# Reordering the seven block products of the second FFN matmul, with the Pool operand sums, residual loads and spill DMAs rescheduled to suit

A Trainium2 kernel in Tile, reviewed for correctness before it was run.

## The reference

~~~python
import math
import jax, jax.numpy as jnp
from jax import lax
import numpy as np
D_MODEL = 1024
BATCH = 1
SEQ = 1024
DEPTH = 1
DEC_BATCH = 8
DEC_SEQ = 8
PAST_LEN = 8192
PAGE_SIZE = 128
D_FF = 2816
POOL_WINDOWS = (2, 4, 8, 16)
N_POOL_GROUPS = 4
POOL_WIDTH = D_MODEL
POOL_GROUP = POOL_WIDTH // N_POOL_GROUPS
POOL_HIST = 16 - 1
SSD_EXPAND = 2
D_INNER = SSD_EXPAND * D_MODEL
SSD_HEAD_DIM = 64
N_SSD_HEADS = D_INNER // SSD_HEAD_DIM
N_SSD_GROUPS = 4
HEADS_PER_GROUP = N_SSD_HEADS // N_SSD_GROUPS
D_STATE = 128
CONV_WIDTH = 4
BC_DIM = N_SSD_GROUPS * D_STATE
CONV_DIM = D_INNER + 2 * BC_DIM
CHUNK = 128
N_BRANCHES = 2
IN_PROJ_DIM = POOL_WIDTH + D_INNER + CONV_DIM + N_SSD_HEADS + N_BRANCHES * D_MODEL
EPS = 1e-6
kernel_name = 'hybrid_pool_ssd_macaron_step'
def rmsnorm(x, g):
    xf = x.astype(jnp.float32)
    y = xf * lax.rsqrt(jnp.mean(xf * xf, axis=-1, keepdims=True) + EPS)
    return (y * g.astype(jnp.float32)).astype(x.dtype)
def swiglu(x, w_in, w_out):
    gu = x @ w_in
    g, u = gu[..., :D_FF], gu[..., D_FF:]
    return (jax.nn.silu(g) * u) @ w_out
def pool_mix(u_ext, T, out_pos0, w_group, scale):
    Bsz = u_ext.shape[0]
    f32 = jnp.float32
    uf = u_ext.astype(f32)
    cs = jnp.concatenate([jnp.zeros((Bsz, 1, POOL_WIDTH), f32), jnp.cumsum(uf, axis=1)], axis=1)
    pos = out_pos0 + jnp.arange(T)
    means = []
    for gi, w in enumerate(POOL_WINDOWS):
        c0, c1 = gi * POOL_GROUP, (gi + 1) * POOL_GROUP
        s = cs[:, POOL_HIST + 1:, c0:c1] - cs[:, POOL_HIST + 1 - w:POOL_HIST + 1 - w + T, c0:c1]
        cnt = jnp.minimum(pos + 1, w).astype(f32)
        means.append(s / cnt[None, :, None])
    d = jnp.concatenate(means, axis=-1) - uf[:, POOL_HIST:]
    d = d.astype(u_ext.dtype).reshape(Bsz, T, N_POOL_GROUPS, POOL_GROUP)
    y = jnp.einsum('btgc,gcd->btgd', d, w_group).reshape(Bsz, T, POOL_WIDTH)
    return y * scale
def causal_conv(xbc, hist, w, b):
    T = xbc.shape[1]
    xp = jnp.concatenate([hist, xbc], axis=1)
    y = b + xp[:, 0:T] * w[0]
    for k in range(1, CONV_WIDTH):
        y = y + xp[:, k:k + T] * w[k]
    return jax.nn.silu(y), xp[:, -(CONV_WIDTH - 1):]
def ssd_scan(x, dt, A, bm, cm, h0):
    f32 = jnp.float32
    Bsz, T = x.shape[0], x.shape[1]
    L = min(CHUNK, T)
    pad = (-T) % L
    if pad:
        padf = lambda a: jnp.pad(a, [(0, 0), (0, pad)] + [(0, 0)] * (a.ndim - 2))
        x, dt, bm, cm = padf(x), padf(dt), padf(bm), padf(cm)
    Tp = T + pad
    nc = Tp // L
    G, R, P, N = N_SSD_GROUPS, HEADS_PER_GROUP, SSD_HEAD_DIM, D_STATE
    xr = x.astype(f32).reshape(Bsz, nc, L, G, R, P)
    dtr = dt.astype(f32).reshape(Bsz, nc, L, G, R)
    br = bm.astype(f32).reshape(Bsz, nc, L, G, N)
    cr = cm.astype(f32).reshape(Bsz, nc, L, G, N)
    a_cs = jnp.cumsum(dtr * A.reshape(G, R), axis=2)
    xdt = xr * dtr[..., None]
    acs_t = jnp.moveaxis(a_cs, 2, -1)
    causal = jnp.tril(jnp.ones((L, L), dtype=bool))
    seg = jnp.where(causal, acs_t[..., :, None] - acs_t[..., None, :], -jnp.inf)
    decay = jnp.exp(seg)
    cb = jnp.einsum('bclgn,bcsgn->bcgls', cr, br)
    y_diag = jnp.einsum('bcgrls,bcsgrp->bclgrp', cb[:, :, :, None] * decay, xdt)
    decay_end = jnp.exp(a_cs[:, :, -1:] - a_cs)
    st = jnp.einsum('bclgn,bclgr,bclgrp->bcgrpn', br, decay_end, xdt)
    chunk_decay = jnp.exp(a_cs[:, :, -1])
    def step(h, inp):
        s_c, d_c = inp
        return h * d_c[..., None, None] + s_c, h
    h_last, h_prev = lax.scan(step, h0.astype(f32).reshape(Bsz, G, R, P, N),
                              (jnp.moveaxis(st, 1, 0), jnp.moveaxis(chunk_decay, 1, 0)))
    h_prev = jnp.moveaxis(h_prev, 0, 1)
    y_off = jnp.einsum('bclgn,bcgrpn,bclgr->bclgrp', cr, h_prev, jnp.exp(a_cs))
    y = (y_diag + y_off).reshape(Bsz, Tp, N_SSD_HEADS, P)[:, :T]
    return y, h_last.reshape(Bsz, N_SSD_HEADS, P, N)
def token_mixing(hn, pool_hist, out_pos0, conv_hist, ssm_h0, w_in, pool_w_group, pool_scale,
                 pool_w_out, conv_w, conv_b, dt_bias, a_log, d_skip, ssd_norm, ssd_w_out, w_o):
    f32 = jnp.float32
    Bsz, T, _ = hn.shape
    proj = hn @ w_in
    s1 = POOL_WIDTH
    s2 = s1 + D_INNER
    s3 = s2 + CONV_DIM
    s4 = s3 + N_SSD_HEADS
    u, z, xbc, dt_raw, gate_logits = (proj[..., :s1], proj[..., s1:s2], proj[..., s2:s3],
                                      proj[..., s3:s4], proj[..., s4:])
    u_ext = jnp.concatenate([pool_hist.astype(u.dtype), u], axis=1)
    branch_pool = pool_mix(u_ext, T, out_pos0, pool_w_group, pool_scale) @ pool_w_out
    new_pool = u_ext[:, -POOL_HIST:]
    xbc_c, new_conv = causal_conv(xbc, conv_hist.astype(xbc.dtype), conv_w, conv_b)
    xs = xbc_c[..., :D_INNER].reshape(Bsz, T, N_SSD_HEADS, SSD_HEAD_DIM)
    bm = xbc_c[..., D_INNER:D_INNER + BC_DIM].reshape(Bsz, T, N_SSD_GROUPS, D_STATE)
    cm = xbc_c[..., D_INNER + BC_DIM:].reshape(Bsz, T, N_SSD_GROUPS, D_STATE)
    dt = jax.nn.softplus(dt_raw.astype(f32) + dt_bias.astype(f32))
    A = -jnp.exp(a_log.astype(f32))
    y, new_ssm = ssd_scan(xs, dt, A, bm, cm, ssm_h0)
    y = y + d_skip.astype(f32)[:, None] * xs.astype(f32)
    yg = (y.reshape(Bsz, T, D_INNER) * jax.nn.silu(z.astype(f32)))
    yg = yg.reshape(Bsz, T, N_SSD_GROUPS, D_INNER // N_SSD_GROUPS)
    yg = yg * lax.rsqrt(jnp.mean(yg * yg, axis=-1, keepdims=True) + EPS)
    y = (yg.reshape(Bsz, T, D_INNER) * ssd_norm.astype(f32)).astype(hn.dtype)
    branch_ssd = y @ ssd_w_out
    gates = jax.nn.sigmoid(gate_logits.astype(f32)).reshape(Bsz, T, N_BRANCHES, D_MODEL)
    merged = (gates[:, :, 0] * branch_pool.astype(f32) + gates[:, :, 1] * branch_ssd.astype(f32)).astype(hn.dtype)
    return merged @ w_o, new_pool, new_conv, new_ssm
def setup_inputs(seed: int = 0) -> dict:
    key = jax.random.key(seed)
    ks = iter(jax.random.split(key, 32))
    nrm = lambda shape, scale: scale * jax.random.normal(next(ks), shape, jnp.float32)
    gain = lambda shape: 1.0 + nrm(shape, 0.05)
    Lr = DEPTH
    x_prompt = nrm((BATCH, SEQ, D_MODEL), 1.0)
    x_sample = nrm((DEC_BATCH, DEC_SEQ, D_MODEL), 1.0)
    state_pool = nrm((Lr, DEC_BATCH, POOL_HIST, POOL_WIDTH), 1.0)
    state_conv = nrm((Lr, DEC_BATCH, CONV_WIDTH - 1, CONV_DIM), 1.0)
    state_ssm = nrm((Lr, DEC_BATCH, N_SSD_HEADS, SSD_HEAD_DIM, D_STATE), 0.5)
    norm_ffn1 = gain((Lr, D_MODEL))
    ffn1_w_in = nrm((Lr, D_MODEL, 2 * D_FF), D_MODEL ** -0.5)
    ffn1_w_out = nrm((Lr, D_FF, D_MODEL), D_FF ** -0.5)
    norm_mix = gain((Lr, D_MODEL))
    w_in = nrm((Lr, D_MODEL, IN_PROJ_DIM), D_MODEL ** -0.5)
    pool_w_group = nrm((Lr, N_POOL_GROUPS, POOL_GROUP, POOL_GROUP), POOL_GROUP ** -0.5)
    pool_scale = gain((Lr, POOL_WIDTH))
    pool_w_out = nrm((Lr, POOL_WIDTH, D_MODEL), POOL_WIDTH ** -0.5)
    conv_w = nrm((Lr, CONV_WIDTH, CONV_DIM), CONV_WIDTH ** -0.5)
    conv_b = nrm((Lr, CONV_DIM), 0.02)
    dt0 = jnp.exp(jax.random.uniform(next(ks), (Lr, N_SSD_HEADS), jnp.float32,
                                     minval=math.log(1e-3), maxval=math.log(1e-1)))
    dt_bias = dt0 + jnp.log(-jnp.expm1(-dt0))
    a_log = jnp.log(jax.random.uniform(next(ks), (Lr, N_SSD_HEADS), jnp.float32, minval=1.0, maxval=16.0))
    d_skip = gain((Lr, N_SSD_HEADS))
    ssd_norm = gain((Lr, D_INNER))
    ssd_w_out = nrm((Lr, D_INNER, D_MODEL), D_INNER ** -0.5)
    w_o = nrm((Lr, D_MODEL, D_MODEL), D_MODEL ** -0.5)
    norm_ffn2 = gain((Lr, D_MODEL))
    ffn2_w_in = nrm((Lr, D_MODEL, 2 * D_FF), D_MODEL ** -0.5)
    ffn2_w_out = nrm((Lr, D_FF, D_MODEL), D_FF ** -0.5)
    norm_final = gain((D_MODEL,))
    return {'x_prompt': x_prompt, 'x_sample': x_sample, 'state_pool': state_pool,
            'state_conv': state_conv, 'state_ssm': state_ssm, 'norm_ffn1': norm_ffn1,
            'ffn1_w_in': ffn1_w_in, 'ffn1_w_out': ffn1_w_out, 'norm_mix': norm_mix, 'w_in': w_in,
            'pool_w_group': pool_w_group, 'pool_scale': pool_scale, 'pool_w_out': pool_w_out,
            'conv_w': conv_w, 'conv_b': conv_b, 'dt_bias': dt_bias, 'a_log': a_log,
            'd_skip': d_skip, 'ssd_norm': ssd_norm, 'ssd_w_out': ssd_w_out, 'w_o': w_o,
            'norm_ffn2': norm_ffn2, 'ffn2_w_in': ffn2_w_in, 'ffn2_w_out': ffn2_w_out,
            'norm_final': norm_final}
def reference(x_prompt, x_sample, state_pool, state_conv, state_ssm, norm_ffn1, ffn1_w_in,
              ffn1_w_out, norm_mix, w_in, pool_w_group, pool_scale, pool_w_out, conv_w, conv_b,
              dt_bias, a_log, d_skip, ssd_norm, ssd_w_out, w_o, norm_ffn2, ffn2_w_in,
              ffn2_w_out, norm_final):
    def layer(x, pool_hist, out_pos0, conv_hist, h0, l):
        x = x + 0.5 * swiglu(rmsnorm(x, norm_ffn1[l]), ffn1_w_in[l], ffn1_w_out[l])
        mix, new_pool, new_conv, new_ssm = token_mixing(
            rmsnorm(x, norm_mix[l]), pool_hist, out_pos0, conv_hist, h0, w_in[l], pool_w_group[l],
            pool_scale[l], pool_w_out[l], conv_w[l], conv_b[l], dt_bias[l], a_log[l], d_skip[l],
            ssd_norm[l], ssd_w_out[l], w_o[l])
        x = x + mix
        x = x + 0.5 * swiglu(rmsnorm(x, norm_ffn2[l]), ffn2_w_in[l], ffn2_w_out[l])
        return x, new_pool, new_conv, new_ssm
    xp, xs = x_prompt, x_sample
    pp, cp, sp, ps, cs, ss = [], [], [], [], [], []
    for l in range(DEPTH):
        xp, a, b, c = layer(xp, jnp.zeros((BATCH, POOL_HIST, POOL_WIDTH), xp.dtype), 0,
                            jnp.zeros((BATCH, CONV_WIDTH - 1, CONV_DIM), xp.dtype),
                            jnp.zeros((BATCH, N_SSD_HEADS, SSD_HEAD_DIM, D_STATE), jnp.float32), l)
        pp.append(a); cp.append(b); sp.append(c)
        xs, d, e, f = layer(xs, state_pool[l], PAST_LEN, state_conv[l], state_ssm[l], l)
        ps.append(d); cs.append(e); ss.append(f)
    y_prompt = rmsnorm(xp, norm_final)
    y_sample = rmsnorm(xs, norm_final)
    return (y_prompt, y_sample, jnp.stack(pp), jnp.stack(cp), jnp.stack(sp),
            jnp.stack(ps), jnp.stack(cs), jnp.stack(ss))
_drawn_inputs = setup_inputs
def setup_inputs(seed=0):
    import zlib
    import numpy as np
    out = dict(_drawn_inputs(seed))
    spreads = {}
    factors = {'pool_scale': 2.941, 'd_skip': 22.967, 'norm_ffn2': 3.301, 'ssd_norm': 2.734}
    for name, (base, spread) in spreads.items():
        noise = np.random.default_rng([zlib.crc32(name.encode()), seed]).standard_normal(out[name].shape)
        drawn = base * np.exp(spread * noise) if base else spread * noise
        out[name] = __import__('jax').numpy.asarray(drawn.astype(out[name].dtype))
    for name, factor in factors.items():
        out[name] = (out[name] * factor).astype(out[name].dtype)
    return out
~~~

## The kernel before

This version passed the check below.

Parts that the change does not touch are left out, as marked.

~~~python
from contextlib import ExitStack
import concourse.bass as bass
import concourse.tile as tile
from concourse import mybir
from concourse.masks import make_identity
from concourse._compat import with_exitstack
F32 = mybir.dt.float32
F32R = mybir.dt.float32r
I32 = mybir.dt.int32
AF = mybir.ActivationFunctionType
ALU = mybir.AluOpType
P = 128
D = 1024
KD = D // P
FF = 2816
NFF = FF // P
SEQ = 1024
NB, NT = 8, 8
NS = NB * NT
EPS = 1e-6
HIST = 15
CH = 128
NH, NG, HPG, HD, DS = 32, 4, 8, 64, 128
CONVD = 3072
OFF_U, OFF_Z, OFF_X, OFF_B, OFF_C = 0, 1024, 3072, 5120, 5632
OFF_DT, OFF_G0, OFF_G1 = 6144, 6176, 7200
HALVES = (0, 1)
NTOK = (512, 576)
PIECES = (((0, 512),), ((0, 288), (288, 576)), ((0, 256),), ((256, 576),))
HALF_OF = (0, 1, 1, 1)
NPAIR = (256, 288)
N_ACT, N_PAIR, N_BIG, N_PD = 42, 8, 3, 4
N_RAW, N_W = 6, 3
N_FX, N_S, N_PDF = 17, 4, 6
N_PLAIN, N_APART = (3, 2), 1
N_GATE = (6, 4)
PRODUCTS = (("1", 0), ("2", 1), ("6", 0), ("5", 2), ("7", 0), ("3", 2), ("4", 0))
N_FP = 4
STEP = (5.0, 3.8)
STEP_S = 1.0
POST, RIPE = 1.0, 3.0
GP = (1.5, 1.2)
HN_AT, HN_PACE = 3.0, 2.0
MP = 2.0
R_WAIT0 = 3.5
R_WAIT = 0.5
F_Y = 0.5
X1_AT = 4.0
T_AT, T_PACE = 2.0, 1.5
TURN_AT, CONST_AT = 60.0, 40.0
HP, HP_ST, HP_EV, HP_SC = 40, 0, 60, 80
SETS = (((0,), (1,), (2,), (3,)), ((0, 1), (2,), (3,)))
PART_AT, PART_W, PART_PACE = 20.0, 4.0, 3.0
NKK, NQ, NA = NFF // 2, 272, 32
ORDER2 = "2517436"
BLOCKS2 = {"1": ((0, 0), (1, 1)), "2": ((0, 1), (1, 1)), "3": ((0, 0),), "4": ((1, 1),), "5": ((0, 0), (1, 0)),
           "6": ((0, 1), (0, 0)), "7": ((1, 0), (1, 1))}
MINUS2 = "67"
INTO2 = {"1": ((0, 0, 1), (1, 1, 1)), "2": ((1, 0, 1), (1, 1, -1)), "3": ((0, 1, 1), (1, 1, 1)),
         "4": ((0, 0, 1), (1, 0, 1)), "5": ((0, 0, -1), (0, 1, 1)), "6": ((1, 1, 1),), "7": ((0, 0, 1),)}
IN_PAIRS = "214"
LO_POOL = "36"
X_AT, X_PACE = 5.0, 2.2
SUM_PACE = 1.5
@with_exitstack
def tile_hybrid_pool_ssd_macaron(
    ctx: ExitStack,
    tc: tile.TileContext,
    x_prompt, x_sample, state_pool, state_conv, state_ssm,
    norm_ffn1, ffn1_w_in, ffn1_w_out, norm_mix, w_in, pool_w_group, pool_scale, pool_w_out,
    conv_w, conv_b, dt_bias, a_log, d_skip, ssd_norm, ssd_w_out, w_o,
    norm_ffn2, ffn2_w_in, ffn2_w_out, norm_final,
    c_tri, c_strict, c_tri_s, c_strict_s, c_bsel, c_invcnt,
    y_prompt, y_sample, new_pool_p, new_conv_p, new_ssm_p, new_pool_s, new_conv_s, new_ssm_s,
):
    nc = tc.nc
    V, S, T, G = nc.vector, nc.scalar, nc.tensor, nc.gpsimd
    dma = nc.sync.dma_start
    cp = ctx.enter_context(tc.tile_pool(name="const", bufs=1))
    sp = ctx.enter_context(tc.tile_pool(name="work", bufs=2))
    dp = ctx.enter_context(tc.tile_pool(name="dram", bufs=1, space=bass.MemoryType.DRAM))
# ... lines 82 to 85 left out
    def act(shape=(P, 576), dt=F32, name="a"):
        return sp.tile(list(shape), dt, tag="act", bufs=N_ACT, name=nm(name))
    def pair(n, name="hl"):
        t = sp.tile([P, 2, 576], F32R, tag="pair", bufs=N_PAIR, name=nm(name))
        return t[:, 0, :n], t[:, 1, :n], t
    stage = {}
    def open_stage(name, npd):
        st = ExitStack()
        stage["p"] = st.enter_context(tc.tile_pool(name=name, bufs=2))
        stage["ps"] = st.enter_context(tc.tile_pool(name=name + "_psum", bufs=8, space=bass.MemoryType.PSUM))
        stage["npd"], stage["name"] = npd, name
        return st
    def big(dt=F32, name="b"):
        return stage["p"].tile([P, 4, 576], dt, tag="big", bufs=N_BIG, name=nm(name))
    def small(shape, name="s", bufs=2, dt=F32, pool=None):
        return (pool or stage["p"]).tile(list(shape), dt, tag=name, bufs=bufs, name=nm(name))
    def fx(dt=F32, name="x"):
        if stage["name"] == "mix":
            return act((P, 576), dt, name)
        return stage["p"].tile([P, 592], dt, tag="fx", bufs=N_FX, name=nm(name))
    def psum(tag="ps", name="ps"):
        npd = stage["npd"]
        return stage["ps"].tile([P, 512], F32, tag=tag, bufs=npd if tag == "pd" else 8 - npd, name=nm(name))
# ... lines 109 to 132 left out
    def finish(c):
        while not c.done:
            c.step()
    def tick():
        while chains:
            c = min(chains, key=lambda q: q.due)
            if c.due > pe[0]:
# ... lines 140 to 147 left out
    def const(shape, src, name):
        t = cp.tile(list(shape), F32, tag=name, name=name)
        nc.scalar.dma_start(t, src)
        return t
    ident = cp.tile([P, P], F32, tag="ident", name="ident")
    make_identity(nc, ident)
    ones = cp.tile([P, P], F32, tag="ones", name="ones")
    G.memset(ones, 1.0)
    mhalf = cp.tile([P, 8], F32, tag="mhalf", name="mhalf")
# ... lines 157 to 172 left out
    cols = cp.tile([P, nr], F32, tag="cols", name="cols")
# ... lines 174 to 184 left out
    tri = cp.tile([P, P], F32, tag="tri", name="tri")
    strict = cp.tile([P, P], F32, tag="strict", name="strict")
    tri_s = cp.tile([NS, NS], F32, tag="tri_s", name="tri_s")
    strict_s = cp.tile([NS, NS], F32, tag="strict_s", name="strict_s")
    bsel = cp.tile([NS, NB], F32, tag="bsel", name="bsel")
    bsel3 = cp.tile([96, 4], F32, tag="bsel3", name="bsel3")
    invcnt = cp.tile([P, 16], F32, tag="invcnt", name="invcnt")
    dtb = cp.tile([NH, 1], F32, tag="dtb", name="dtb")
    Abc = cp.tile([P, NH], F32, tag="Abc", name="Abc")
    Dcol = cp.tile([P, 16], F32, tag="Dcol", name="Dcol")
# ... lines 195 to 214 left out
    xspill = [[dp.tile([P, NTOK[h]], F32, tag=f"xs{h}_{m}", name=f"xspill{h}_{m}") for m in range(KD)] for h in HALVES]
    accd = [[dp.tile([P, NTOK[h]], F32, tag=f"ac{h}_{m}", name=f"accd{h}_{m}") for m in range(KD)] for h in HALVES]
    acs_d = [dp.tile([4, NH, CH], F32, tag=f"acsd{h}", name=f"acsd{h}") for h in HALVES]
    acs_sd = dp.tile([NH, NS], F32, tag="acssd", name="acssd")
    cd_sd = dp.tile([NH, NB], F32, tag="cdsd", name="cdsd")
    dtd_sd = dp.tile([NS, NH], F32, tag="dtdsd", name="dtdsd")
    def spill(name, n):
        return [[dp.tile([P, NTOK[h]], F32, tag=f"{name}{h}_{k}", name=f"{name}{h}_{k}") for k in range(n)] for h in HALVES]
    convd, zd, gd, dhd, dld = (spill(*a) for a in (("cv", 24), ("zd", 16), ("gd", 16), ("dh", KD), ("dl", KD)))
    xnd = [dp.tile([P, NTOK[0]], F32, tag=f"xn{k}", name=f"xnd{k}") for k in range(KD)]
    dtp = [dp.tile([P, 576], F32, tag=f"dtp{h}", name=f"dtp{h}") for h in HALVES]
# ... lines 226 to 228 left out
    def load_w(w, k0, nk, c0, ncol=P, behind=None, keep=False):
        if (k0, c0) in ahead:
            return ahead.pop((k0, c0))
        if (w.tensor.name, k0, c0) in parted:
            nth[0] += 1
            out = []
            for t, src in zip(("wh", "wl"), parted[w.tensor.name, k0, c0]):
                if nth[0] % 2:
                    o = sp.tile([P, 4 * P], F32, tag="wraw", bufs=N_RAW, name=nm(t)).bitcast(F32R)
                else:
                    o = sp.tile([P, 4 * P], F32R, tag=t, bufs=N_W, name=nm(t))
# ... lines 240 to 243 left out
        raw, wh, wl = (sp.tile([P, 4 * P], d, tag=t, bufs=n, name=nm(t))[:, : nk * ncol]
# ... lines 245 to 252 left out
        if keep:
            to = [dp.tile([P, nk * P], F32, tag=nm("part"), name=nm("part")) for _ in range(2)]
# ... lines 255 to 259 left out
    def part(w, chunks, wait=PART_W, pace=PART_PACE):
        for k0, nk, c0 in chunks:
# ... lines 262 to 267 left out
            to = [dp.tile([P, nk * P], F32, tag=nm("part"), name=nm("part")) for _ in range(2)]
            dma(to[0], a.bitcast(F32))
            dma(to[1], t)
            parted[w.tensor.name, k0, c0] = to
            yield pace
    def products(out, Wh, Wl, kk, cs, xs, k, nk):
        for ps_, (W, lo_) in enumerate(((Wh, False), (Wh, True), (Wl, False))):
            for (h, fh, fl), pts in zip(xs, out):
                X = (fl if lo_ else fh)[k]
                for pt, (a, b) in zip(pts, PIECES[h]):
                    mm(pt[:, : b - a], W[:, kk, cs], X[:, a:b],
                       start=(k == 0 and ps_ == 0), stop=(k == nk - 1 and ps_ == 2))
    def banks(xs, tag, name):
        return [[psum(tag, name) for _ in PIECES[x[0]]] for x in xs]
    def dense(w, rk0, nk, c0, xs, tag="pd", name="pd", keep=False):
        out = banks(xs, tag, name)
        for kb in range(0, nk, 4):
            n4 = min(4, nk - kb)
            wh, wl = load_w(w, rk0 + kb, n4, c0, keep=keep and xs[0][0] == 0)
            for kk in range(n4):
                products(out, wh, wl, kk, slice(0, P), xs, kb + kk, nk)
                tick()
        return out
# ... lines 291 to 308 left out
    def rstd(tiles, h, count, out, pace=1.0):
        N = NTOK[h]
        nch = 4 + h
        s = act((P, N), name="ssq")
        for i, x in enumerate(tiles):
# ... lines 314 to 319 left out
            if i % 2:
                yield pace
        yield 2.0 * max(pace, 0.75)
        pt = psum("ps", "pss")
        for c in range(nch):
# ... lines 325 to 352 left out
    def wino_weights(w, ka, kb, nk, ca, cb, raws=None):
# ... lines 354 to 356 left out
        def add(a, b, op, name):
            t = stage["p"].tile([P, 4 * P], F32, tag="wsum", bufs=N_S, name=nm(name))[:, : nk * P]
# ... lines 359 to 361 left out
        def parts(a):
            wh, wl = (sp.tile([P, 4 * P], F32R, tag=t, bufs=N_W, name=nm(t))[:, : nk * P] for t in ("wh", "wl"))
# ... lines 364 to 368 left out
        yield parts(a12)
        s1 = add(a21, a22, ALU.add, "s1")
        s2 = add(s1, a11, ALU.subtract, "s2")
        yield parts(s2)
        yield parts(s1)
        s3 = add(a11, a21, ALU.subtract, "s3")
        yield parts(s3)
# ... lines 376 to 378 left out
    def wino_raw(w, ka, kb, nk, ca, cb):
        out = []
        for k0, c0 in ((ka, ca), (kb, ca), (ka, cb), (kb, cb)):
            raw = sp.tile([P, 4 * P], F32, tag="wraw", bufs=N_RAW, name=nm("wraw"))[:, : nk * P]
# ... lines 383 to 385 left out
    def wino(weights, nk, xs, after, beside=True):
        banks = [[None] * 3 for _ in xs]
        for (p, b), (wh, wl) in zip(PRODUCTS, weights):
            for i, (h, X) in enumerate(xs):
# ... lines 390 to 394 left out
                if h == 0 and beside:
                    both = banks[i][b].rearrange("p (a b) -> p a b", a=2)
                    for k in range(nk):
                        x = X[p][k]
                        mm(both, wh[:, k, :], x, start=new and k == 0, stop=False, free=True)
                        mm(out, wl[:, k, :], x[:, 0, :], start=False, stop=k == nk - 1, free=True)
                    after(p, i, banks[i])
# ... lines 402 to 408 left out
                tick()
    def combine(h, xn, hi, lo, hl, X, pace):
        n = NPAIR[h]
        f, s_ = slice(0, n), slice(n, 2 * n)
# ... lines 413 to 418 left out
        def put(src, p, a=None, b=None):
            both = None
            if a is None:
                t = act((P, 576), F32R, "X")
                a, b = t[:, f], t[:, s_]
                both = t[:, : 2 * n].rearrange("p (a b) -> p a b", a=2)
            S.activation(a, src, AF.Copy)
            V.tensor_tensor(b, src, a.bitcast(F32), op=ALU.subtract)
            X[p].append((a, b) if h else both)
        for i in range(4):
            a, b = xn[i], xn[4 + i]
# ... lines 430 to 433 left out
            put(a[:, s_], "5")
            yield pace
            sub(a[:, f], t2, a[:, f])
            sub(b[:, f], b[:, f], t2)
            put(a[:, f], "7")
            yield pace
        yield None
        for i in range(4):
            put(xn[4 + i][:, f], "4", hi[i][:, s_], lo[i][:, s_])
            if h == 0:
                X["4"][i] = hl[i][:, :, s_]
            yield pace
    def ffn_in(wi, ff, xs):
        out = {}
        def after0(p, i, bk):
            A, B, C = bk
# ... lines 450 to 458 left out
            if p == "2":
                V.tensor_tensor(g[:, : 2 * n], B, t[:, : 2 * n], op=ALU.add)
                halves(g[:, f], g)
                if len(xs) > 1:
                    S.activation(g[:, f], g[:, f], AF.Silu)
            elif p == "6":
                S.copy(v[:, : 2 * n], A)
                if len(xs) == 1:
                    tc.keep_in_program_order(S.activation(g[:, f], g[:, f], AF.Silu))
            elif p == "5":
# ... lines 469 to 482 left out
        def after(p, i, bk):
# ... lines 484 to 487 left out
            A, B, C = (b[:, :n] if b is not None else None for b in bk)
# ... lines 489 to 512 left out
    def ffn_in_plain(wi, ff, x):
# ... lines 514 to 516 left out
        for kb in (0, 4):
            ws = [load_w(wi, kb, 4, c0 + ff * P) for c0 in (0, FF)]
            for kk in range(4):
                for pts, (wh, wl) in zip((pg, pu), ws):
                    products([pts], wh, wl, kk, slice(0, P), [x], kb + kk, KD)
                    tick()
        func(g, pg, h, AF.Silu)
# ... lines 524 to 528 left out
    def produced(ff, h, g, spilled=False):
        made[ff, h] = None if spilled else g
        kk, odd = divmod(ff, 2)
        if odd:
            if h == 1:
                dma(xq["5"][kk], g[:, NA : NA + 2 * NQ])
        elif h == 0:
            dma(xq["2"][kk][:, :512], g[:, :512])
        else:
            dma(xq["2"][kk][:, 512 : 512 + NA], g[:, :NA])
        if odd and all((2 * kk + i, q) in made for i in range(2) for q in HALVES):
            summing.append(start(sums(kk), SUM_PACE))
    def sums(kk):
        t = {}
        for i in range(2):
            for h in HALVES:
                g = made.pop((2 * kk + i, h))
                if g is None:
                    g = fx(name="gr")
                    dma(g[:, : NTOK[h]], hdram[h][2 * kk + i])
                    yield 2.0
                t[i, h] = g
        e0, e1, o0, o1 = t[0, 0], t[0, 1], t[1, 0], t[1, 1]
        a, s, b0, b1, n = slice(0, 512), slice(512, 512 + NA), slice(NA, NA + 512), slice(NA + 512, 2 * NA + 512), 2 * NQ
        def both(p, out, x0, x1, y, op):
            G.tensor_tensor(out[:, a], x0[:, a], y[:, b0], op=op)
            G.tensor_tensor(out[:, s], x1[:, :NA], y[:, b1], op=op)
            dma(xq[p][kk], out[:, :n])
        both("6", fx(name="s6"), e0, e1, e1, ALU.add)
        yield SUM_PACE
        both("7", fx(name="s7"), o0, o1, o1, ALU.add)
        yield SUM_PACE
        both("1", fx(name="s1"), e0, e1, o1, ALU.add)
        yield SUM_PACE
        G.tensor_tensor(o0[:, a], o0[:, a], e0[:, a], op=ALU.subtract)
        G.tensor_tensor(o0[:, s], o1[:, :NA], e1[:, :NA], op=ALU.subtract)
        dma(xq["4"][kk], o0[:, :n])
        yield SUM_PACE
        G.tensor_tensor(e1[:, NA : NA + n], e1[:, NA : NA + n], o1[:, NA : NA + n], op=ALU.subtract)
        dma(xq["3"][kk], e1[:, NA : NA + n])
    def operands(prep, plain):
        X, behind = [{}, {}], []
        for h in HALVES:
            finish(prep[h][0])
            x = prep[h][1][0]
            gen = combine(h, x[3], x[1], x[2], x[4], X[h], T_PACE)
            def first(gen):
                for p in gen:
                    if p is None:
                        return
                    yield p
            c = start(first(gen), T_AT)
            plain(x[:3])
            behind.append(start(rest(c, gen)))
        for c in behind:
            finish(c)
        return X
    def ffn(wi, wo, prep, after, half=None, side=None):
        def plain(x):
            for ff in range(N_PLAIN[x[0]]):
                ffn_in_plain(wi, ff, x)
        X = operands(prep, plain)
# ... lines 591 to 602 left out
    def second_weights(wo, p, kp, n2, m0):
        raws = []
        for x, y in BLOCKS2[p]:
            raw = sp.tile([P, 4 * P], F32, tag="wraw", bufs=N_RAW, name=nm("wraw"))[:, : n2 * 2 * P]
            c0 = (4 * y + m0) * P
            dma(raw.rearrange("p (k c) -> p k c", c=2 * P),
                wo.rearrange("(k t p) c -> p t k c", t=2, p=P)[:, x, kp : kp + n2, c0 : c0 + 2 * P])
            raws.append(raw)
        with tc.high_priority(hp[0]):
            if len(raws) > 1:
                s = stage["p"].tile([P, 4 * P], F32, tag="wsum", bufs=N_S, name=nm("ws"))[:, : n2 * 2 * P]
# ... lines 614 to 616 left out
            wh, wl = (sp.tile([P, 4 * P], F32R, tag=t, bufs=N_W, name=nm(t))[:, : n2 * 2 * P] for t in ("wh", "wl"))
# ... lines 618 to 620 left out
    def second(wo, after, half):
        X, C = {p: [] for p in ORDER2}, {}
        n = 2 * NQ
        def fetch_x(p, kks, pace):
            for kk in kks:
                if p in IN_PAIRS and kk < N_PAIR:
                    a, t, _ = pair(576, "hp")
                    t = t.bitcast(F32)
                else:
                    t, a = act((P, 576), F32, "hr"), act((P, 576), F32R, "hh")
                dma(t[:, :n], xq[p][kk])
                S.activation(a[:, :n], t[:, :n], AF.Identity)
                (G if p in LO_POOL else V).tensor_tensor(t[:, :n].bitcast(F32R), t[:, :n], a[:, :n].bitcast(F32), op=ALU.subtract)
                X[p].append((a, t.bitcast(F32R)))
                yield pace
        def residual(ms):
            for m in ms:
                for h in HALVES:
                    C[m, h] = fx(name="x")
                    dma(C[m, h][:, : NTOK[h]], xspill[h][m])
                yield 1.0
        def add(pt, m, side, c, sign):
            if side:
                to = [(1, NA + NQ * c, 0, NQ)]
            else:
                to = [(0, 0, 0, NQ)] if c == 0 else [(0, NQ, 0, NQ - NA), (1, 0, NQ - NA, NA)]
            for h, at, of, w in to:
                o = C[m, h][:, at : at + w]
                V.scalar_tensor_tensor(o, pt[:, of : of + w], 0.5 * sign, o, op0=ALU.mult, op1=ALU.add)
        finish(start(fetch_x(ORDER2[0], range(NKK - 1), 0.0)))
        ahead = start(fetch_x(ORDER2[0], range(NKK - 1, NKK), 0.0))
        for at, p in enumerate(ORDER2):
            finish(ahead)
            if at + 1 < len(ORDER2):
                last = at + 2 == len(ORDER2)
                ahead = start(fetch_x(ORDER2[at + 1], range(NKK), 1.6 if last else X_PACE), 14.0 if last else X_AT)
            for m0 in (0, 2):
                pts = [[psum("pd", "po") for _ in range(2)] for _ in range(2)]
                for kp in range(0, NKK, 2):
                    n2 = min(2, NKK - kp)
                    W2 = second_weights(wo, p, kp, n2, m0)
                    for j in range(2):
                        for k in range(n2):
                            xh, xl = X[p][kp + k]
                            for i, (w, x) in enumerate(((0, xh), (0, xl), (1, xh))):
                                for c in range(2):
                                    mm(pts[j][c][:, :NQ], W2[w][:, k, j * P : (j + 1) * P], x[:, c * NQ : (c + 1) * NQ],
                                       start=kp + k == 0 and i == 0, stop=kp + k == NKK - 1 and i == 2)
                            tick()
                    if at == 0 and kp == 2:
                        while summing:
                            finish(summing.pop())
                        res = start(residual(range(4, KD) if m0 == 0 else range(4)))
                if at == 0:
                    finish(res)
                with tc.high_priority(HP_EV):
                    for j in range(2):
                        for c in range(2):
                            for y, side, sign in INTO2[p]:
                                add(pts[j][c], 4 * y + m0 + j, side, c, sign)
            if p == "4":
                after(0, [C[m, 0] for m in range(KD)])
            if p == "3" and half:
                half(1, [C[m, 1] for m in range(KD)])
        after(1, [C[m, 1] for m in range(KD)])
    def rest(c, gen):
        finish(c)
        yield from gen
    xq = {p: [dp.tile([P, 2 * NQ], F32, tag=f"xq{p}_{k}", name=f"xq{p}_{k}") for k in range(NKK)] for p in ORDER2}
    hdram = [[dp.tile([P, NTOK[h]], F32, tag=f"hd{h}_{k}", name=f"hd{h}_{k}") for k in range(NFF)] for h in HALVES]
    def blocks_of(h):
        bl = [(x_prompt[0, (4 * h + i) * P : (4 * h + i + 1) * P, :], i * P, P) for i in range(4)]
        if h == 1:
            bl.append((x_sample.rearrange("b t d -> (b t) d"), 512, NS))
        return bl
    def load_x(h, out):
        N = NTOK[h]
        blocks = blocks_of(h)
        nb = len(blocks)
        ss = small((P, 4, 5), "xss", 2)
        if h == 1:
# ... lines 702 to 732 left out
        for k in range(KD):
            pt = psum("ps", "ptx")
            for i in range(4):
                mm(pt[:, i * P : (i + 1) * P], raws[i][k // 4][:, (k % 4) * P : (k % 4 + 1) * P], dg[i])
            x = fx(name="xn") if k >= 4 else act((P, 576), name="xn")
            a, b, both = (act((P, 576), F32R, "hi"), act((P, 576), F32R, "lo"), None) if h else pair(576)
            g = cols[:, i_g1 + k : i_g1 + k + 1]
            S.activation(x[:, :512], pt, AF.Copy, scale=g)
            V.tensor_scalar_mul(a[:, :512], pt, g)
            if h == 1:
                ps_ = pq[:, k * NS : (k + 1) * NS]
                S.activation(x[:, 512:N], ps_, AF.Copy, scale=g)
                V.tensor_scalar_mul(a[:, 512:N], ps_, g)
            (G if k % 2 else V).tensor_tensor(b[:, :N], x[:, :N], a[:, :N].bitcast(F32), op=ALU.subtract)
            hi[k], lo[k], xn[k], hl[k] = a, b, x, both
            yield 0.9
        out.append((h, hi, lo, xn, hl))
    def turn_x(h):
        for q in range(2):
            x = [fx(name="xr") for _ in range(4)]
            for src, c0, c in blocks_of(h):
                t = fx(name="xin2")
                dma(t[:c, :512], src[:, q * 512 : (q + 1) * 512])
                yield 4.0
                pt = psum("ps", "ptr")
                for k in range(4):
                    tr(pt[:, k * P : k * P + c], t[:c, k * P : (k + 1) * P], ident[:c, :c])
                for k in range(4):
                    (V.tensor_copy if k % 2 else S.copy)(x[k][:, c0 : c0 + c], pt[:, k * P : k * P + c])
                yield 2.0
            for k in range(4):
                dma(xspill[h][q * 4 + k], x[k][:, : NTOK[h]])
    def norm_parts(xt, h, gi, out, pace=1.0, away=None):
        N = NTOK[h]
        rr = []
        yield from rstd([t[:, :N] for t in xt], h, D, rr, pace)
        hi, lo, xn, hl = [], [], [], []
        for k in range(KD):
            x = fx(name="xn") if k >= 4 and not away else act((P, 576), name="xn")
            a, b, both = (act((P, 576), F32R, "hi"), act((P, 576), F32R, "lo"), None) if h else pair(576)
            V.scalar_tensor_tensor(x[:, :N], xt[k][:, :N], cols[:, gi + k : gi + k + 1], rr[0], op0=ALU.mult, op1=ALU.mult)
            split(x[:, :N], a[:, :N], b[:, :N])
            hi.append(a)
            lo.append(b)
            xn.append(x)
            hl.append(both)
            if away:
                dma(away[k], x[:, :N])
            yield pace
        out.append((h, hi, lo, xn, hl))
    wi1 = ffn1_w_in[0]
    prep1m = [None, None]
    def after1(h, xt):
        o = []
        if h == 0:
            prep1m[0] = start(norm_parts(xt, 0, i_gm, o, HN_PACE, xnd), HN_AT), o
        for m in range(KD):
            dma(xspill[h][m], xt[m][:, : NTOK[h]])
        if h == 1:
            finish(prep1m[0][0])
            _, hi, lo, _, hl = prep1m[0][1][0]
            xn = [fx(name="xn") if k >= 4 else act((P, 576), name="xn") for k in range(KD)]
            for k in (0, 4, 1, 5, 2, 6, 3, 7):
                dma(xn[k][:, : NTOK[0]], xnd[k])
            prep1m[0][1][0] = (0, hi, lo, xn, hl)
            prep1m[1] = start(norm_parts(xt, 1, i_gm, o, 1.2), 0.5), o
    def mix_dt(h, xs):
        N = NTOK[h]
        nch = 4 + h
        n = nch * NH
        pd = dense(W, 0, KD, OFF_DT, xs, name="pdt")[0]
        dfm = fx(name="dfm")[:NH, :N]
        for pt, (a, b) in zip(pd, PIECES[h]):
            S.activation(dfm[:, a:b], pt[:NH, : b - a], AF.Identity, bias=dtb)
        def chain():
            yield 8
            pt = psum("ps", "pdtT")
            t1, t2, all_ = (fx(name="dt") for _ in range(3))
# ... lines 811 to 870 left out
    uhist = cp.tile([P, KD, HIST], F32, tag="uhist", name="uhist")
    chist = cp.tile([P, 24, 3], F32, tag="chist", name="chist")
    W = w_in[0]
    BASE = {"c": OFF_X, "u": OFF_U, "z": OFF_Z, "g": OFF_G0}
    BEFORE = {"c": 3, "u": HIST, "z": 0, "g": 0}
# ... lines 876 to 886 left out
    def post_conv(h, ct, raw, new):
        N = NTOK[h]
# ... lines 889 to 909 left out
    def post_u(h, k, raw, smp):
        N = NTOK[h]
# ... lines 912 to 914 left out
        sh, q = 1, 0
        while sh < w:
            nx = fx(name="us")
            V.tensor_tensor(nx[:, 2 * sh - 1 : HIST + 512], cur[:, 2 * sh - 1 : HIST + 512],
# ... lines 919 to 955 left out
    def done(kind, i, h, raw):
        H, N = BEFORE[kind], NTOK[h]
        if kind in "zg":
            post((post_z if kind == "z" else post_gate)(h, i, raw[:, :N]))
            return
        keep = (chist if kind == "c" else uhist)[:, i, :]
        if h == 0:
            G.memset(raw[:, :H], 0.0)
            G.tensor_copy(keep, raw[:, 512 : 512 + H])
        else:
            G.tensor_copy(raw[:, :H], keep)
        new = raw[:, H + 512 : H + 576].rearrange("p (b t) -> p b t", t=NT)
        smp = None
# ... lines 969 to 974 left out
        else:
            if h == 1:
                smp = hists.pop(("u", i))
                G.tensor_copy(smp[0][:, :, HIST:], new)
            post(post_u(h, i, raw, smp))
# ... lines 980 to 984 left out
    def state_out(kind, i, rows_):
        n = rows_.shape[1]
        def put():
# ... lines 988 to 996 left out
            yield POST
            if len(got) < 2:
                return
            segs = ((0, P, 16 + i % 4), (P, P, 20 + i % 4)) if i >= 16 else ((0, 2 * P, i // 2 * 2),)
# ... lines 1001 to 1008 left out
    def proj_pair(kind, ia, ib, xs):
        H, c0 = BEFORE[kind], BASE[kind]
        out = {}
        hurry[0] = True
        while len(work) > 4:
            poster[0].step()
        hurry[0] = False
# ... lines 1016 to 1027 left out
        def after(p, i, bk):
# ... lines 1029 to 1031 left out
            if p == "1":
                new = act if len(xs) == 1 else fx
                out[i] = {"a": new(name="ra"), "b": new(name="rb")}
            o = out[i]
            a, b = o["a"], o["b"]
            af, as_, bf, bs = a[:, H : H + n], a[:, H + n : H + 2 * n], b[:, H : H + n], b[:, H + n : H + 2 * n]
            A, B, C = bk
# ... lines 1039 to 1044 left out
        def leave(p, h, n, o, af, as_, bf, bs, *bk):
            A, B, C = (x[:, :n] if x is not None else None for x in bk)
# ... lines 1047 to 1061 left out
    def in_proj(prep):
# ... lines 1063 to 1071 left out
        X = operands(prep, plain)
        both = [(h, X[h]) for h in HALVES]
        last = [False]
        def worker():
            while work or not last[0]:
                if work and (last[0] or hurry[0] or work[0][0] <= pe[0]):
                    yield from work.pop(0)[1]
                else:
                    yield 1.0
# ... lines 1081 to 1083 left out
        for i in range(N_GATE[0], 16, 2):
            proj_pair("g", i, i + 1, both)
        for g in range(NG):
            for kind, ia, ib in (("c", 16 + g, 20 + g), ("c", 4 * g, 4 * g + 1), ("c", 4 * g + 2, 4 * g + 3),
                                 ("u", 2 * g, 2 * g + 1), ("z", 4 * g, 4 * g + 1), ("z", 4 * g + 2, 4 * g + 3)):
                proj_pair(kind, ia, ib, both)
        ahead_d = [{}, {}]
        for h, k in ((0, 0), (0, 1), (1, 0), (1, 1), (0, 2), (0, 3)):
            ahead_d[h][k] = load_d(h, k)
        for i in range(N_GATE[1], N_GATE[0], 2):
            proj_pair("g", i, i + 1, both[1:])
        last[0] = True
        for c_ in dts + [split_so, c]:
# ... lines 1097 to 1131 left out
    def reload(h):
        t = []
        for m in range(KD):
            x_ = act((P, NTOK[h]), name="xr")
            dma(x_, xspill[h][m])
            t.append(x_)
        return t
    def pool_branch():
# ... lines 1140 to 1147 left out
        for gi in range(4):
            if gi < 3:
                fetch_d(gi + 1)
            wh, wl = load_w(wg[gi], 0, 2, 0, 2 * P)
            xs = [(h, *zip(*(d[h].pop(k) for k in (2 * gi, 2 * gi + 1)))) for h in HALVES]
            for j in range(2):
                m = gi * 2 + j
# ... lines 1155 to 1166 left out
        for m in range(KD):
# ... lines 1168 to 1172 left out
            for kb in (0, 4):
                wh, wl = load_w(pool_w_out[0], kb, 4, m * P)
                for h in HALVES:
                    for kk in range(4):
                        products([out[h]], wh, wl, kk, slice(0, P), [(h, *f[h])], kb + kk, KD)
                        tick()
            for h in HALVES:
# ... lines 1180 to 1209 left out
    def ssd_a(h, g, c, Bf, Cf, xs4, dts, h0s):
        dt, acs, dtd, cd, cdp = dts
        smp = c == 4
        L = NS if smp else CH
# ... lines 1214 to 1272 left out
    UNITS = [(pr, bh) for bh in range(2) for pr in range(4)]
# ... lines 1274 to 1278 left out
    def ssd_b(h, g, c, a, hold, Cf, y4, dts, h0s):
# ... lines 1280 to 1286 left out
        if smp:
# ... lines 1288 to 1297 left out
            for i, (pr, bh) in enumerate(units):
                if i + 3 < len(units):
                    h0s[i + 3] = load_state(g, units[i + 3])
                hTs[pr], h0 = turn(h0s[i]), h0s.pop(i)
                gp = g * 4 + pr
                for b in range(4):
# ... lines 1304 to 1392 left out
    def gating(h, g, y4, zs, out):
        N = NTOK[h]
# ... lines 1395 to 1398 left out
        yield from rstd([y4[:, j, :N] for j in range(4)], h, 512, rr, GP[0])
        while h * NG + g - 2 >= freed[0]:
            yield 1.0
        yh, yl = [], []
# ... lines 1403 to 1412 left out
    def fetch(h, g):
        N = NTOK[h]
# ... lines 1415 to 1436 left out
    def scan():
# ... lines 1438 to 1440 left out
        for i, (h, g) in enumerate(todo):
            if (h, g) == (0, 1):
                dts.append(fetch_dts(1))
            nxt = fetch(*todo[i + 1]) if i + 1 < len(todo) else None
            yn, zs = [], []
            yield from ssd_group(h, g, *cur, dts[h], zs)
# ... lines 1447 to 1450 left out
    def scanned(h, g):
        while (h, g) not in gated:
            cs.step()
        finish(gated[h, g][0])
# ... lines 1455 to 1458 left out
    def ssd_out(h, gs, acc):
        yn = ynorm(h, gs)
        for m in range(KD):
            pb = dense(ssd_w_out[0], gs[0] * 4, 4 * len(gs), m * P, [yn], name="pso")[0]
            if gs[0] == 0:
                acc[m] = act((P, NTOK[h]), name="acc2")
            with tc.high_priority(HP_EV):
                for pt, (a, b) in zip(pb, PIECES[h]):
                    if gs[0] == 0:
                        S.copy(acc[m][:, a:b], pt[:, : b - a])
                    else:
                        V.tensor_tensor(acc[m][:, a:b], acc[m][:, a:b], pt[:, : b - a], op=ALU.add)
        freed[0] += len(gs)
    def merge(h, gs, acc):
        N = NTOK[h]
# ... lines 1474 to 1487 left out
        for m in range(KD):
            pb = dense(ssd_w_out[0], gs[0] * 4, 4 * len(gs), m * P, [yn], name="pso")[0]
            while merged[0] <= m:
                ch.step()
            a_, b_ = act((P, N), F32R, "mh"), act((P, N), F32R, "ml")
# ... lines 1493 to 1498 left out
            ml.append(b_)
        freed[0] += len(gs)
        return mh, ml
    def out_proj(h, mh, ml):
        N = NTOK[h]
        out = []
        for ms in ((0, 1),) + tuple((m,) for m in range(2, KD)):
            po = [banks([(h,)], "pd", "pwo")[0] for _ in ms]
            xs = []
            for m in ms:
                x_ = act((P, N), name="x2")
                dma(x_, xspill[h][m])
                xs.append(x_)
            for kb in (0, 4):
                for m, pts in zip(ms, po):
                    wh, wl = load_w(w_o[0], kb, 4, m * P)
                    for kk in range(4):
                        products([pts], wh, wl, kk, slice(0, P), [(h, mh, ml)], kb + kk, KD)
                        tick()
            for m, pts, x_ in zip(ms, po, xs):
                with tc.high_priority(HP_EV):
                    for pt, (a, b) in zip(pts, PIECES[h]):
                        V.tensor_tensor(x_[:, a:b], x_[:, a:b], pt[:, : b - a], op=ALU.add)
                dma(xspill[h][m], x_)
                if h == 1:
                    out.append(x_)
# ... lines 1525 to 1554 left out
    def final_head(g):
# ... lines 1556 to 1562 left out
        yield 1.0
        for i in range(len(parts[g])):
            turn_out(g, 0, i)
            yield 0.7 if g else 1.5
    def final(g):
        nb = len(parts[g])
        if g == 0:
            yield F_Y
# ... lines 1571 to 1591 left out
    xf = []
    def half2(g, xt):
        finish(fin[-1])
        xf.append(xt)
        fin.append(start(final_head(g)))
    def after2(g, xt):
        if g == 0:
            def whole():
                xf.append(xt)
                yield from final_head(0)
                yield from final(0)
# ... lines 1603 to 1610 left out
_INS = ['x_prompt', 'x_sample', 'state_pool', 'state_conv', 'state_ssm', 'norm_ffn1', 'ffn1_w_in',
# ... lines 1612 to 1614 left out
_OUTS = [((1, 1024, 1024), 'float32'), ((8, 8, 1024), 'float32'), ((1, 1, 15, 1024), 'float32'),
# ... lines 1616 to 1629 left out
def kernel(**inputs):
# ... lines 1631 to 1638 left out
    for name, a in named:
        arrays[f"in_{name}_dram"] = a
        args.append(nc.dram_tensor(f"in_{name}_dram", a.shape, _mybir.dt.from_np(a.dtype), kind="ExternalInput").ap())
    for i, (shape, dtype) in enumerate(_OUTS):
        dt = _mybir.dt.from_np(_np.dtype(dtype))
        args.append(nc.dram_tensor(f"out_{i}_dram", shape, dt, kind="ExternalOutput").ap())
    with _tile.TileContext(nc) as tc:
        tile_hybrid_pool_ssd_macaron(tc, *args)
    r = _run(nc, [arrays], core_ids=[0])
    return tuple(r.results[0][f"out_{i}_dram"] for i in range(len(_OUTS)))
~~~

## The change

The second FFN matmul runs as seven Winograd-style block products. The new order puts product 4 first and product 7 last among those that feed the first token half, so that half finishes on a product with a single destination. The generator that forms summed operands now computes 7 and 4 early and issues each store two steps after its arithmetic, so the DMA queue does not wait on Pool. Residual loads follow the blocks that the first product now touches. The spill, transposed-input and normalised-activation transfers are also spread out in time.

~~~diff
--- before.py
+++ after.py
@@ -39,9 +39,9 @@
 STEP = (5.0, 3.8)
 STEP_S = 1.0
 POST, RIPE = 1.0, 3.0
 GP = (1.5, 1.2)
-HN_AT, HN_PACE = 3.0, 2.0
+HN_AT, HN_PACE = 3.0, 3.2
 MP = 2.0
 R_WAIT0 = 3.5
 R_WAIT = 0.5
 F_Y = 0.5
@@ -51,15 +51,15 @@
 HP, HP_ST, HP_EV, HP_SC = 40, 0, 60, 80
 SETS = (((0,), (1,), (2,), (3,)), ((0, 1), (2,), (3,)))
 PART_AT, PART_W, PART_PACE = 20.0, 4.0, 3.0
 NKK, NQ, NA = NFF // 2, 272, 32
-ORDER2 = "2517436"
+ORDER2 = "4251736"
 BLOCKS2 = {"1": ((0, 0), (1, 1)), "2": ((0, 1), (1, 1)), "3": ((0, 0),), "4": ((1, 1),), "5": ((0, 0), (1, 0)),
            "6": ((0, 1), (0, 0)), "7": ((1, 0), (1, 1))}
 MINUS2 = "67"
 INTO2 = {"1": ((0, 0, 1), (1, 1, 1)), "2": ((1, 0, 1), (1, 1, -1)), "3": ((0, 1, 1), (1, 1, 1)),
          "4": ((0, 0, 1), (1, 0, 1)), "5": ((0, 0, -1), (0, 1, 1)), "6": ((1, 1, 1),), "7": ((0, 0, 1),)}
-IN_PAIRS = "214"
+IN_PAIRS = "457"
 LO_POOL = "36"
 X_AT, X_PACE = 5.0, 2.2
 SUM_PACE = 1.5
 @with_exitstack
@@ -547,26 +547,37 @@
                     g = fx(name="gr")
                     dma(g[:, : NTOK[h]], hdram[h][2 * kk + i])
                     yield 2.0
                 t[i, h] = g
+        late_ = []
         e0, e1, o0, o1 = t[0, 0], t[0, 1], t[1, 0], t[1, 1]
         a, s, b0, b1, n = slice(0, 512), slice(512, 512 + NA), slice(NA, NA + 512), slice(NA + 512, 2 * NA + 512), 2 * NQ
         def both(p, out, x0, x1, y, op):
             G.tensor_tensor(out[:, a], x0[:, a], y[:, b0], op=op)
             G.tensor_tensor(out[:, s], x1[:, :NA], y[:, b1], op=op)
-            dma(xq[p][kk], out[:, :n])
-        both("6", fx(name="s6"), e0, e1, e1, ALU.add)
-        yield SUM_PACE
+            late_.append((xq[p][kk], out[:, :n]))
+        def keep():
+            while len(late_) > 1:
+                dma(*late_.pop(0))
         both("7", fx(name="s7"), o0, o1, o1, ALU.add)
-        yield SUM_PACE
-        both("1", fx(name="s1"), e0, e1, o1, ALU.add)
         yield SUM_PACE
         G.tensor_tensor(o0[:, a], o0[:, a], e0[:, a], op=ALU.subtract)
         G.tensor_tensor(o0[:, s], o1[:, :NA], e1[:, :NA], op=ALU.subtract)
-        dma(xq["4"][kk], o0[:, :n])
+        late_.append((xq["4"][kk], o0[:, :n]))
         yield SUM_PACE
+        keep()
+        both("6", fx(name="s6"), e0, e1, e1, ALU.add)
+        yield SUM_PACE
+        keep()
+        both("1", fx(name="s1"), e0, e1, o1, ALU.add)
+        yield SUM_PACE
+        keep()
         G.tensor_tensor(e1[:, NA : NA + n], e1[:, NA : NA + n], o1[:, NA : NA + n], op=ALU.subtract)
-        dma(xq["3"][kk], e1[:, NA : NA + n])
+        late_.append((xq["3"][kk], e1[:, NA : NA + n]))
+        yield SUM_PACE
+        keep()
+        yield SUM_PACE
+        dma(*late_.pop(0))
     def operands(prep, plain):
         X, behind = [{}, {}], []
         for h in HALVES:
             finish(prep[h][0])
@@ -669,17 +680,17 @@
                             tick()
                     if at == 0 and kp == 2:
                         while summing:
                             finish(summing.pop())
-                        res = start(residual(range(4, KD) if m0 == 0 else range(4)))
+                        res = start(residual((0, 4, 1, 5) if m0 == 0 else (2, 6, 3, 7)))
                 if at == 0:
                     finish(res)
                 with tc.high_priority(HP_EV):
                     for j in range(2):
                         for c in range(2):
                             for y, side, sign in INTO2[p]:
                                 add(pts[j][c], 4 * y + m0 + j, side, c, sign)
-            if p == "4":
+            if p == "7":
                 after(0, [C[m, 0] for m in range(KD)])
             if p == "3" and half:
                 half(1, [C[m, 1] for m in range(KD)])
         after(1, [C[m, 1] for m in range(KD)])
@@ -752,9 +763,9 @@
             x = [fx(name="xr") for _ in range(4)]
             for src, c0, c in blocks_of(h):
                 t = fx(name="xin2")
                 dma(t[:c, :512], src[:, q * 512 : (q + 1) * 512])
-                yield 4.0
+                yield 7.0
                 pt = psum("ps", "ptr")
                 for k in range(4):
                     tr(pt[:, k * P : k * P + c], t[:c, k * P : (k + 1) * P], ident[:c, :c])
                 for k in range(4):
@@ -775,20 +786,23 @@
             hi.append(a)
             lo.append(b)
             xn.append(x)
             hl.append(both)
+            yield pace
             if away:
                 dma(away[k], x[:, :N])
-            yield pace
         out.append((h, hi, lo, xn, hl))
     wi1 = ffn1_w_in[0]
     prep1m = [None, None]
     def after1(h, xt):
         o = []
         if h == 0:
             prep1m[0] = start(norm_parts(xt, 0, i_gm, o, HN_PACE, xnd), HN_AT), o
-        for m in range(KD):
-            dma(xspill[h][m], xt[m][:, : NTOK[h]])
+        def away():
+            for m in range(KD):
+                dma(xspill[h][m], xt[m][:, : NTOK[h]])
+                yield 2.0
+        start(away(), 5.0)
         if h == 1:
             finish(prep1m[0][0])
             _, hi, lo, _, hl = prep1m[0][1][0]
             xn = [fx(name="xn") if k >= 4 else act((P, 576), name="xn") for k in range(KD)]
~~~

## The check

The check is the build for the chip, then a run in the instruction-level simulator with its race detector on. The run must end, and the outputs must be finite and agree with the reference within bounds. The ways it can end:

A. it passes
B. a data race: two accesses to the same memory (SBUF, PSUM or DRAM) that nothing orders, a PSUM bank conflict among them
C. a semaphore race: a wait that different increments can meet, or an increment or clear that is not ordered with a wait and can change what the wait sees
D. deadlock or hang: instructions wait on each other for ever, whether the build finds the cycle, the simulator stops, or the run times out
E. NaN or inf turns up in an output or on the way
F. wrong values: finite, but they differ from the reference by more than the check allows
G. a read of memory that was never written or still holds another tile's data, or an access out of bounds
H. the build refuses the kernel: no space, an operand or instruction that the hardware rules do not allow, or a check of the builder such as low-precision accumulation
I. the chip stops the program with an error

## The review, before the run

**Completion of outputs: safe.** From `INTO2`, side 0 is fed by products 1, 2, 4, 5 and 7. In "4251736" the last of these is 7, so `if p == "7": after(0, ...)` is right. Side 1, y=0 is fed by 5 and 3, so `half` after "3" still holds.

**Residual loads: safe.** Product 4 writes y=0 and y=1, so it needs m = 0, 1, 4, 5 at m0=0 and m = 2, 3, 6, 7 at m0=2. The new tuples give exactly these, and `finish(res)` precedes the adds.

**Slots for X: unchanged.** `IN_PAIRS` "457" occupies positions 0, 2 and 4, as "214" did in the old order. The `act` and `pair` counts (42 and 8) see the same pattern, and "3" and "6" keep their places.

**Arithmetic in `sums`: safe.** 7 reads `o0` before 4 overwrites it. 6 and 1 read `e1` before 3 overwrites it. `late_` and `keep()` issue 7, 4, 6, 1, 3 once each, the last by `dma(*late_.pop(0))`. A late store depends only on sums already formed, so it adds no slot cycle among the 17 `fx` tiles.

**Deferred spills: safe.** `away()` takes about 5 + 16 units. For half 0 it runs under product 3. For half 1 it runs under the input projection, where `norm_parts` reads the same tiles. The delayed `dma(away[k], ...)` is emitted before `finish(prep1m[0][0])` returns. `turn_x` with 7.0 needs roughly 160 units after its start, and the FFN input phase is longer.

**Operand availability for the first product: least trusted.** `second` opens with `finish(start(fetch_x(ORDER2[0], range(NKK - 1), 0.0)))`. It then starts the fetch of kk=10, and the loop begins with `finish(ahead)`. All eleven reads of `xq[ORDER2[0]]` are therefore emitted before the first matmul of `second`.

With "2" first this was sound, because `produced` stores `xq["2"][kk]` directly. `xq["4"][kk]` is stored only by the generator `sums(kk)`.

That generator is started by `summing.append(start(sums(kk), SUM_PACE))` when the fourth tile of a pair arrives. Whichever kk is completed by the last `produced` call has its chain started just before `second`. The store of 4 now comes in the second `keep()`, after three yields. With the initial delay that is 4 × 1.5 = 6 units, and only `tick()` or a finish of that chain advances it.

`finish` on `fetch_x` steps only `fetch_x`. The visible drain is `while summing: finish(summing.pop())`, which sits at `at == 0 and kp == 2`, after the fetches and after matmuls on kk 0 to 3. Nothing in the diff moves it earlier.

For at least one kk, then, the trace contains `dma(t[:, :n], xq["4"][kk])` before any write to that DRAM tile. Tile follows program order, so it cannot make the read wait for a later store; it can only hold the store behind the read. Earlier kk are fine, since a later `ffn_in` gives their chains enough ticks.

In the first FFN that tile has never been written. The build may refuse the read, or the simulator returns NaN, which would enter the product 4 accumulation. In the second FFN the tile would hold the first FFN's data.

The one escape is a drain of `summing` in the lines of `ffn` left out. That is unlikely, because it would make the drain inside `second` redundant in the passing version.

**Numerics.** Only summation order changes, which is harmless.

Chances: A 14, B 3, C 1, D 8, E 18, F 5, G 44, H 6, I 1.

Forecast: G

## The result

The version produced NaN or inf.

~~~text
NonfiniteError: xq4_10_284 has 69632 nan elements, 100%
~~~

## The repair

A later version passed the same check. Against the failing version:

~~~diff
--- before.py
+++ after.py
@@ -653,40 +653,43 @@
         def add(pt, m, side, c, sign):
             if side:
                 to = [(1, NA + NQ * c, 0, NQ)]
             else:
                 to = [(0, 0, 0, NQ)] if c == 0 else [(0, NQ, 0, NQ - NA), (1, 0, NQ - NA, NA)]
             for h, at, of, w in to:
                 o = C[m, h][:, at : at + w]
                 V.scalar_tensor_tensor(o, pt[:, of : of + w], 0.5 * sign, o, op0=ALU.mult, op1=ALU.add)
         finish(start(fetch_x(ORDER2[0], range(NKK - 1), 0.0)))
-        ahead = start(fetch_x(ORDER2[0], range(NKK - 1, NKK), 0.0))
+        ahead = None
         for at, p in enumerate(ORDER2):
-            finish(ahead)
+            if ahead:
+                finish(ahead)
             if at + 1 < len(ORDER2):
                 last = at + 2 == len(ORDER2)
-                ahead = start(fetch_x(ORDER2[at + 1], range(NKK), 1.6 if last else X_PACE), 14.0 if last else X_AT)
+                ahead = start(fetch_x(ORDER2[at + 1], range(NKK), 1.6 if last else X_PACE), 14.0 if last else X_AT if at else 8.0)
             for m0 in (0, 2):
                 pts = [[psum("pd", "po") for _ in range(2)] for _ in range(2)]
                 for kp in range(0, NKK, 2):
                     n2 = min(2, NKK - kp)
                     W2 = second_weights(wo, p, kp, n2, m0)
                     for j in range(2):
                         for k in range(n2):
                             xh, xl = X[p][kp + k]
                             for i, (w, x) in enumerate(((0, xh), (0, xl), (1, xh))):
                                 for c in range(2):
                                     mm(pts[j][c][:, :NQ], W2[w][:, k, j * P : (j + 1) * P], x[:, c * NQ : (c + 1) * NQ],
                                        start=kp + k == 0 and i == 0, stop=kp + k == NKK - 1 and i == 2)
                             tick()
                     if at == 0 and kp == 2:
                         while summing:
                             finish(summing.pop())
+                        if m0 == 0:
+                            finish(start(fetch_x(p, range(NKK - 1, NKK), 0.0)))
                         res = start(residual((0, 4, 1, 5) if m0 == 0 else (2, 6, 3, 7)))
                 if at == 0:
                     finish(res)
                 with tc.high_priority(HP_EV):
                     for j in range(2):
                         for c in range(2):
                             for y, side, sign in INTO2[p]:
                                 add(pts[j][c], 4 * y + m0 + j, side, c, sign)
             if p == "7":
~~~

## Which parts matter

Each of these was run through the same check:

- only the part of the repair at lines 662 to 667 (from `ahead = start(fetch_x(ORDER2[0], range(NKK - 1, NKK), 0.0))`) of the failing version: was refused by the build ("IndexError: list index out of range /   line 1661, in kernel: tile_hybrid_pool_ssd_macaron(tc, *args) /   line 1141, in tile_hybrid_pool_ssd_macaron: ffn(wi1, ffn1_w_out[0], prep1, after1, side=side())")
- only the part of the repair at lines 684 to 684 (from `res = start(residual((0, 4, 1, 5) if m0 == 0 else (2, 6, 3, 7)))`) of the failing version: produced NaN or inf, as before

## Why

The message names `xq4_10_284`. It is the DRAM tile `xq["4"][10]`, made as `dp.tile([P, 2 * NQ], F32, ...)`. Its size is 128 × 2 × 272 = 69632 elements, so the whole tile was NaN. Nothing had stored to it when it was read.

The read comes from the start of `second`. `finish(start(fetch_x(ORDER2[0], range(NKK - 1), 0.0)))` loads kk 0 to 9. Then `ahead = start(fetch_x(ORDER2[0], range(NKK - 1, NKK), 0.0))` takes kk = 10, and `finish(ahead)` at `at == 0` forces `dma(t[:, :n], xq[p][kk])` before the first matmul.

The change made `ORDER2[0]` equal to "4". With "2" first the early read was sound, because `produced` stores `xq["2"][kk]` itself, from even `ff`; for kk = 10 that is ff = 20. `xq["4"][kk]` has one writer, the generator `sums(kk)`. It is started by `produced` only when both `ff` of the pair exist for both halves.

For kk = 10 that needs ff = 21, the last of `NFF` = 22. In the new `sums` the store of 4 leaves in the second `keep()`, after three yields. The drain that forces it, `finish(summing.pop())`, stands at `at == 0 and kp == 2`, behind the fetch. The read therefore comes before the store in program order, and Tile can only keep that order.

The repair moves the read. `ahead = None` with `if ahead:` drops the early fetch of kk = 10. `finish(start(fetch_x(p, range(NKK - 1, NKK), 0.0)))` puts it after the drain, in the `m0 == 0` pass only. By then `sums(10)` has issued every store, so the read is ordered behind its writer. The operand is first used at kp = 10, later in the same loop. This cures the fault; it does not silence the check.

The two single-part runs show that both halves are needed.
- Without the early fetch but with no later one, the build stops with "IndexError: list index out of range". That fits `X[p][kp + k]` at index 10 of a ten-entry list.
- With the later fetch added but the early one kept, NaN or inf appears as before.

The changed start delay, 8.0 in place of `X_AT` for the second product, was not run on its own. It does not touch the read of `xq["4"][10]`, and whether it is needed for anything is not settled.

Nothing in the rest of the change needed mending, since the passing version keeps it. That covers `HN_PACE`, the 7.0 in `turn_x`, `away()`, the `late_` stores, `IN_PAIRS`, the residual order and `if p == "7"`. The reads of kk 0 to 9 are also unchanged by the repair, so their stores come early enough.

A tile that is NaN throughout fits the first FFN, where it had never been written. Were `second` to run again for the second FFN, the same read would find the first FFN's operand and give finite wrong values; this was not run.

## On a chip

Yes: the load of `xq["4"][10]` is placed before the store that fills it, so a chip would use whatever bytes that DRAM held, and in the second FFN the first FFN's operand. The result would be wrong, probably without an error. This rests on the code alone, and no run on a chip is shown.

## The review in hindsight

The review named the cause and chose another letter. It traced that "`xq["4"][kk]` is stored only by the generator `sums(kk)`", that the last pair's chain starts just before `second`, and that the drain sits "after the fetches and after matmuls on kk 0 to 3". The message and the repair agree with each of these.

The deciding step was asking, for the new first product, who writes the DRAM operand and when that store is emitted. Comparing it with "2", which `produced` stores directly, showed why the old order had been safe. Its claim that earlier kk are fine also holds, because the repair leaves those reads in place.

The flaw is in how the fault was expected to surface. The review wrote "The build may refuse the read, or the simulator returns NaN" and then put 44 on G against 18 on E. The tile is a DRAM tile, and in the first FFN nothing had stored to it when it was read. It was a load of unwritten DRAM contents, which the check reported here as non-finite data. The NaN was also reported against the DRAM tile itself, not against the product 4 accumulation the review mentions.

## What to carry to other kernels

When the order of consumers changes, find the writer of each operand that is now read earlier, and check that its store is emitted before the load in program order. Look hardest at the last trip when the writer is a background generator: here kk 0 to 9 were stored in time and only kk = 10 was not. Where only a forced drain ensures that the store has been emitted, the read must stand after that drain, and moving the read means removing the early one and adding the late one together, as the two single-part runs show.
